# A change to a kernel

A Trainium2 kernel in raw Bass for eight cores. Each change is traced through the code before it is run; then its result is given, and at the end why.

## The inputs

From the reference program:

~~~python
D_MODEL = 1024
BATCH = 2
SEQ = 8192
DEPTH = 1
CHUNK = 64
N_LEFT_CHUNKS = 8
BAND = (N_LEFT_CHUNKS + 1) * CHUNK
MIX_WIDTH = D_MODEL
CONV_WIDTH = MIX_WIDTH // 2
ATTN_WIDTH = MIX_WIDTH - CONV_WIDTH
HEAD_DIM = 64
N_HEADS = ATTN_WIDTH // HEAD_DIM
CONV_KERNEL = 31
MAX_REL = 128
D_FF = 2816
FFN_CONV_KERNEL = 3
IN_COLS = 2 * CONV_WIDTH + 3 * ATTN_WIDTH
EPS = 1e-6
NEG_INF = -1e30
kernel_name = "chunk_causal_conformer_hybrid_block"
def setup_inputs(seed: int = 0) -> dict:
    key = jax.random.key(seed)
    ks = jax.random.split(key, 20)
    L = DEPTH
    nrm = jax.random.normal
    f32 = jnp.float32
    return {
        "x": nrm(ks[0], (BATCH, SEQ, D_MODEL), f32),
        "norm_mix_pre": 1.0 + 0.05 * nrm(ks[1], (L, D_MODEL), f32),
        "w_in": nrm(ks[2], (L, D_MODEL, IN_COLS), f32) * D_MODEL ** -0.5,
        "conv_dw_w": nrm(ks[3], (L, CONV_KERNEL, CONV_WIDTH), f32) * CONV_KERNEL ** -0.5,
        "conv_dw_b": 0.01 * nrm(ks[4], (L, CONV_WIDTH), f32),
        "conv_ln_g": 1.0 + 0.05 * nrm(ks[5], (L, CONV_WIDTH), f32),
        "conv_ln_b": 0.01 * nrm(ks[6], (L, CONV_WIDTH), f32),
        "rel_bias": 0.5 * nrm(ks[7], (L, N_HEADS, 2 * MAX_REL + 1), f32),
        "w_out": nrm(ks[8], (L, MIX_WIDTH, D_MODEL), f32) * MIX_WIDTH ** -0.5,
        "norm_mix_post": 1.0 + 0.05 * nrm(ks[9], (L, D_MODEL), f32),
        "norm_ffn_pre": 1.0 + 0.05 * nrm(ks[10], (L, D_MODEL), f32),
        "w_up": nrm(ks[11], (L, D_MODEL, 2 * D_FF), f32) * D_MODEL ** -0.5,
        "ffn_dw_w": nrm(ks[12], (L, FFN_CONV_KERNEL, 2 * D_FF), f32) * FFN_CONV_KERNEL ** -0.5,
        "ffn_dw_b": 0.01 * nrm(ks[13], (L, 2 * D_FF), f32),
        "w_down": nrm(ks[14], (L, D_FF, D_MODEL), f32) * D_FF ** -0.5,
        "norm_ffn_post": 1.0 + 0.05 * nrm(ks[15], (L, D_MODEL), f32),
    }
~~~

## The kernel

This version passes the check below. Parts that the changes do not touch are left out, as marked.

~~~python
import itertools
import numpy as np
from contextlib import ExitStack
import concourse.bass as bass
import concourse.mybir as mybir
from concourse.bass_utils import run_bass_kernel_spmd
F32 = mybir.dt.float32
BF16 = mybir.dt.bfloat16
AF = mybir.ActivationFunctionType
ALU = mybir.AluOpType
D = 1024
NT = 21
NQ = 17
OWN = 2048
DFF = 2816
EPS = 1e-6
NB = 53200
NH = 260
NO = 257
QL = 32
class Waiter:
    def __init__(self, eng):
        self.eng = eng
        self.passed = {}
    def wait_ge(self, sem, n):
        if n > 0 and self.passed.get(sem.name, 0) < n:
            self.eng.wait_ge(sem, n)
            self.passed[sem.name] = n
def plan_projections():
    jobs, count, flip = [], {"act": 0, "dve": 0}, 0
    for g, kinds in ((0, "kkkkvvvv"), (1, "kkkkqqqqv"), (2, "kkkkqqqqvvvv")):
        seen = {"k": 0, "q": 0, "v": 0}
        for kind in kinds:
            copies = []
            for _ in range(2 if (g, kind) == (0, "k") else 1):
                eng = ("dve", "act")[flip % 2]
                flip += 1
                count[eng] += 1
                copies.append((eng, count[eng]))
            jobs.append((g, kind, seen[kind], copies))
            seen[kind] += 1
    return jobs, count, flip
STEPS = [(g, hp, pk) for g in range(2, 6) for hp in range(4) for pk in range(5)]
NS = len(STEPS)
NP = NS // 2
PACKS = [[(0, 0, 1), (5, 1, 3)], [(1, 0, 2), (6, 2, 2)], [(2, 0, 3), (7, 3, 1)], [(3, 0, 4)], [(4, 0, 4)]]
NEAR = [(slice(0, 3), 0, 3), (slice(1, 4), 0, 3), (slice(2, 4), 0, 2), (slice(0, 4, 3), 2, 2), (slice(0, 2), 1, 2)]
class Copy:
    def __init__(self, bank, eng, job):
        self.bank, self.eng, self.job, self.n = bank, eng, job, None
VALUES = ((0, 1), (2, 3), (4,), (5, 6, 7), (8, 9))
DVE_JOBS = (18, 20, 23, 25, 28, 30)
CENTERED = {0: [0], 1: [1], 4: [2], 6: [3], 9: [4], 11: [5], 14: [6], 16: [7]}
SCALED = {2: [0, 1], 7: [2, 3], 12: [4, 5], 17: [6, 7]}
TANH = {18: 0, 20: 1, 21: 2, 23: 3, 25: 4, 26: 5, 28: 6, 30: 7}
FIRST_OUT = {35: 0, 36: 1, 37: 2, 38: 3}
SWISH = {19: 0, 21: 1, 22: 2, 24: 3, 26: 4, 27: 5, 29: 6, 31: 7}
Z_STORE = {2: 0, 7: 1, 12: 2, 17: 3}
Z_LOAD = {4: 0, 9: 1, 14: 2, 19: 3}
# ... lines 60 to 73 left out
ORDER = list(range(5, 17)) + [4] + list(range(17, 21)) + [0, 1, 2, 3]
GROUP0 = {0: 0, 1: 4, 2: 5, 3: 9, 4: 13, 5: 17}
def plan_glu():
    out = []
    def block(g, c, h, inside=(), behind=()):
        out.extend([("gate", (g, c, h)), ("sig", (g, c, h))])
        out.extend(inside)
        out.extend([("val", (g, c, h)), ("mul", (g, c, h))])
        out.extend(behind)
    T, Q, U, C, W = [lambda i, k=k: (k, i) for k in ("tile", "square", "norm", "cast", "wqkv")]
# ... lines 84 to 113 left out
GLU = plan_glu()
BLOCK = {}
MIX = {}
# ... lines 117 to 121 left out
N_BLOCK, N_MIX = len(BLOCK), len(MIX)
def tokens(g, h):
    if g == 1:
        return 96, 32
    return (0, 512) if h is None else (256 * h, 256)
E_AT = {3: 0, 5: 1, 7: 2, 11: 3, 13: 4, 15: 5, 17: 6, 19: 7}
HALO_SCORE = {19: 0, 21: 1, 23: 2, 25: 3}
HALO_AV = {21: 0, 23: 1, 25: 2, 27: 3}
SEQ = [(H, j, iv) for H in range(2) for j in range(22) for iv in range(2)]
NRING, PF = 8, 6
def build_program():
    nc = bass.Bass("TRN2", target_bir_lowering=False)
    dr = lambda name, shape, dt=F32, kind="ExternalInput": nc.dram_tensor(name, shape, dt, kind=kind).ap()
    xw = dr("xw", [NT * 128, D])
    flag_d = dr("flag", [128, 1])
    w_glu_d = dr("w_glu", [128, 8 * 1024])
    w_qkv_d = dr("w_qkv", [D, 1536])
# ... lines 139 to 151 left out
    h1s = nc.dram_tensor("h1s", [OWN, D], F32).ap()
    scr1 = nc.dram_tensor("scr1", [4, 128, 8, NH], BF16).ap()
    scr2 = nc.dram_tensor("scr2", [4, 8, 128, NO], F32).ap()
    with ExitStack() as es:
        big = es.enter_context(nc.sbuf_tensor("big", [128, NB], F32))
        PS = es.enter_context(nc.psum_tensor("ps", [128, 8, 512], F32))
        sem = lambda name: es.enter_context(nc.semaphore(name))
        sems = lambda name, n: [sem("%s%d" % (name, i)) for i in range(n)]
        def view(off, shape, dt):
            n = int(np.prod(shape))
            nb = n * (4 if dt == F32 else 2)
            assert off % 4 == 0 and nb % 4 == 0 and off + nb <= NB * 4, (off, nb)
            ap = big[:, off // 4:(off + nb) // 4]
            if dt != F32:
                ap = ap.bitcast(dt)
            if len(shape) == 2:
                ap = ap.rearrange("p (a b) -> p a b", a=shape[0])
            elif len(shape) == 3:
                ap = ap.rearrange("p (a b c) -> p a b c", a=shape[0], b=shape[1])
            return ap
# ... lines 172 to 175 left out
        gbB = view(5120, [1024], F32)
# ... lines 177 to 183 left out
        def newstats(n):
            i = cols[0]
            cols[0] += n
            assert cols[0] <= 448
            return [stat[:, i + k:i + k + 1] for k in range(n)]
# ... lines 189 to 196 left out
        ss2, ms2, rs2 = newstats(NQ), newstats(NQ), newstats(NQ)
        ss3, ms3, rs3 = newstats(NQ), newstats(NQ), newstats(NQ)
        ss4, ms4, rs4 = newstats(17), newstats(17), newstats(16)
        E = view(12288, [8, 4, 128], BF16)
        kT = view(28672, [4, 13 * 128], BF16)
# ... lines 202 to 206 left out
        T = [view(64000 + i * 5120, [20, 16, 8], BF16) for i in range(4)]
        hin = view(84480, [4, 8, NH], BF16)
        conv_outT = view(74240, [4, OWN], BF16)
        attn_outT = view(90752, [4, OWN], BF16)
        attn_h = view(107136, [4, 32], BF16)
        conv_h = view(12264, [4, 2], BF16)
# ... lines 213 to 220 left out
        uT = {2: view(124800, [8, 512], BF16), 1: view(132992, [8, 128], BF16), 0: view(135040, [8, 512], BF16)}
        for i in range(3):
            uT[3 + i] = view(176256 + i * 8192, [8, 512], BF16)
        W_qkv = view(151680, [8, 1536], BF16)
# ... lines 225 to 234 left out
        ones = view(60032, [128], F32)[0:1, :]
        g_row = gbB[0:1, :]
        wst = [view(o, [1024], F32) for o in (84480, 88576, 92672, 96768, 100864, 80384, 143232, 147328)]
        W_out = view(176256, [8, 1024], BF16)
        xt4 = [view(o, [1024], F32) for o in (151680, 155776, 159872, 116352, 120448)]
        h1r4 = [view(o, [1024], F32) for o in (163968, 168064, 172160, 201472)]
        ub4 = [view(108160 + i * 2048, [1024], BF16) for i in range(3)]
        junk4 = view(114304, [1024], BF16)
        u2T = view(12288, [8, 2052], BF16)
        W_down = view(45184, [22, 1024], BF16)
        act_T = view(90240, [22, 1024], BF16)
        wring = [view(135296 + i * 2048, [8, 128], BF16) for i in range(NRING)]
        tA = [view(176256 + i * 4224, [1026], F32) for i in range(3)]
# ... lines 248 to 258 left out
        psb = lambda b: PS[:, b, :]
        psb16 = lambda b: PS[:, b, :].bitcast(BF16)
        two = lambda ap: ap.rearrange("p (a b) -> p a b", a=2)
        group_of = lambda w: 0 if w < 4 else (1 if w == 4 else 2 + (w - 5) // 4)
        def tile_dst(i):
            w = ORDER[i]
            g = group_of(w)
            j = w - GROUP0[g]
            return uT[g][:, :, j * 128:(j + 1) * 128]
# ... lines 268 to 271 left out
        d_xu, d_h1w, d_wup, d_wdown = sems("d_xu", 5), sems("d_h1w", 4), sems("d_wup", NRING), sem("d_wdown")
        d_at = sems("d_at", 4)
# ... lines 274 to 277 left out
        wo_first, wo_mm, tr2, up_mm, dn_mm = sem("wo_first"), sem("wo_mm"), sem("tr2"), sem("up_mm"), sem("dn_mm")
        warmed, sq1, cp1, sig, cpa, expE = sem("warmed"), sem("sq1"), sem("cp1"), sem("sig"), sem("cpa"), sem("expE")
        hexp, csq, lnst, pexp, tanh_s = sem("hexp"), sem("csq"), sem("lnst"), sem("pexp"), sem("tanh_s")
        sq2, sq3, cp2, xs_cp, ta_s, gelu_s, sq4 = sem("sq2"), sem("sq3"), sem("cp2"), sem("xs_cp"), sem("ta_s"), sem("gelu_s"), sem("sq4")
        ones_set, gain_cp, idb, u1, wg_cast, glu = sem("ones_set"), sem("gain_cp"), sem("idb"), sem("u1"), sem("wg_cast"), sem("glu")
        cpd, T_set, far_neg, E_mask, hmul, hrec, hnorm, hcopy = sem("cpd"), sem("T_set"), sem("far_neg"), sem("E_mask"), sem("hmul"), sem("hrec"), sem("hnorm"), sem("hcopy")
        cadd, cbf, var_s, centered, scaled, reord = sem("cadd"), sem("cbf"), sem("var_s"), sem("centered"), sem("scaled"), sem("reord")
        pmul, orec, onorm = sem("pmul"), sem("orec"), sem("onorm")
        gmul2, h1_s, u2_s, tap1, tap0, ffmul, omul, oadd = sem("gmul2"), sem("h1_s"), sem("u2_s"), sem("tap1"), sem("tap0"), sem("ffmul"), sem("omul"), sem("oadd")
        nh1_set, mean1, rstd1, vones, vflag, halved, affine = sem("nh1_set"), sem("mean1"), sem("rstd1"), sem("vones"), sem("vflag"), sem("halved"), sem("affine")
        mean2, rstd2, mean3, rstd3, mean4, rstd4, edge_s = sem("mean2"), sem("rstd2"), sem("mean3"), sem("rstd3"), sem("mean4"), sem("rstd4"), sem("edge_s")
        seq_b, count, flip = plan_projections()
        copies_b = dict(count)
        jobs = plan_attention(count)
        in_kv = {}
        for c in jobs.values():
            in_kv[c.job] = c
        of_copy = {"act": cpa, "dve": cpd}
        job_i = {}
        for g in (3, 4, 5):
            for j in range(4):
                job_i[(g, "v", j)] = len(job_i) + 1
            for c in range(4):
                job_i[(g, "k", c)] = len(job_i) + 1
                job_i[(g, "q", c)] = len(job_i) + 1
        pair = lambda i: 2 * ((i + 1) % 3)
        rows = lambda i: 128 if i else 2
        PU = [PS[:, 3 * i:3 * i + 3, :] for i in range(2)]
        PU2 = [PS[:, 2 * i:2 * i + 2, :] for i in range(3)]
        PD = PS[:, 6:8, :]
        down_bank = lambda tile: 6 if tile % 2 == 0 else 2
        h1w_count = lambda i: 16 * (i // 4 + (1 if i % 4 else 0))
        fill_cols = lambda H: (3, 0, 342) if H == 0 else (2, 2, 512)
        tail_at = {2 * k: NQ + k for k in range(7)}
        multiplied = lambda i: (wo_first, 1) if i == 1 else (wo_mm, max(i, 1))
        def copy_parts(job):
            g, kind, j = job
            if kind == "v":
                return V1[:, slot_of(GROUP0[g] + j), :, 0:64], lambda b: psb(b).rearrange("p (h d) -> p h d", h=8)
            if kind == "k":
                s = slot_of(GROUP0[g]) * 128
                n = 128 if g == 1 else 512
                return kT[:, j, s:s + n], lambda b: psb(b)[:, :n]
            if g == 1:
                return qh[:, j, :], lambda b: psb(b)[:, :QL]
            return qT[g % 2][:, j, :], lambda b: psb(b)[:, :]
        block_bank = {}
        job_bank, halo_bank, hav_bank = {}, {}, {}
# ... lines 326 to 332 left out
            if n in HALO_AV:
                hav_bank[HALO_AV[n]] = next(turn)
        HALO_OUT_BANK = next(turn)
        def b_copy(n, x):
            g, kind, j, _ = seq_b[n - 1]
            if (g, kind) == (0, "k"):
                return (kT[:, j, 0:384], psb(job_bank[n])[:, 128:512]) if x else (kT[:, j, 12 * 128:13 * 128], psb(job_bank[n])[:, 0:128])
            dst, src = copy_parts((g, kind, j))
            return dst, src(job_bank[n])
        def pe_program():
            pe, at = nc.tensor, Waiter(nc.tensor)
            free = {}
            ring = [0]
            def take_bank():
                b = ring[0] % 6
                ring[0] += 1
                if b in free:
                    at.wait_ge(*free[b])
                return b
            def tile_transposes(i):
                ub, pt = ubr[i % 4], psb16(6 + i % 2)
                at.wait_ge(u1, i + 1)
                at.wait_ge(idb, 1)
                at.wait_ge(cp1, i - 1)
                for k in range(8):
                    ins = pe.transpose(out=pt[:, k * 128:(k + 1) * 128], in_=ub[:, k * 128:(k + 1) * 128], identity=ident_b)
                ins.then_inc(tr1, 1)
# ... lines 360 to 382 left out
            for n, (g, kind, j, cs) in enumerate(seq_b, 1):
                at.wait_ge(cp1, tiles_of[g])
                b = take_bank()
                for k in range(8):
                    if kind == "v":
                        ins = pe.matmul(psb(b), lhsT=uT[g][:, k, j * 128:(j + 1) * 128], rhs=W_qkv[:, k, 1024:1536], start=(k == 0), stop=(k == 7))
                    else:
                        lo, N = (96, QL) if (g, kind) == (1, "q") else (0, 128 if g == 1 else 512)
                        col = j * 128 + (512 if kind == "k" else 0)
                        ins = pe.matmul(psb(b)[:, :N], lhsT=W_qkv[:, k, col:col + 128], rhs=uT[g][:, k, lo:lo + N], start=(k == 0), stop=(k == 7))
                ins.then_inc(qkv_mm, 1)
                eng, m = cs[-1]
                free[b] = made[(g, kind, j)] = (of_copy[eng], m)
                if n in HALO_SCORE:
                    hp = HALO_SCORE[n]
                    for key in ((0, "k", hp), (1, "k", hp), (1, "q", hp)):
                        at.wait_ge(*made[key])
                    hb = [take_bank(), take_bank()]
                    for x in range(5):
                        kk = slot_of(4 - x) * 128
                        for hh in range(2):
                            p0 = hh * 64
                            ins = pe.matmul(psb(hb[hh])[:, x * QL:(x + 1) * QL], lhsT=kT[p0:p0 + 64, hp, kk:kk + 128], rhs=qh[p0:p0 + 64, hp, :],
                                            start=(x == 0), stop=(x == 4), skip_group_check=True)
# ... lines 407 to 410 left out
                if n in HALO_AV:
# ... lines 412 to 414 left out
                    at.wait_ge(*made[(1, "v", 0)])
                    at.wait_ge(vflag, 2)
                    at.wait_ge(hmul, 2 * hp + 2)
                    b, px = take_bank(), pT_h[hp % 2]
# ... lines 419 to 431 left out
            def channel_sums(u):
                at.wait_ge(cp1, NT)
                at.wait_ge(cbf, u + 1)
                at.wait_ge(csq, 2 * u + 2)
                for j in range(2):
                    blk = 2 * u + j
                    for bank, src in ((6, cb_ring[u % 3]), (7, csq_ring[u % 3])):
                        ins = pe.matmul(psb(bank)[:, :NO], lhsT=smat, rhs=src[:, j, :], start=(blk == 0), stop=(blk == 31))
                ins.then_inc(sums_mm, 1)
# ... lines 441 to 460 left out
            def take_gen(c):
                if c.bank in held:
                    at.wait_ge(of_copy[held[c.bank].eng], held[c.bank].n)
                else:
                    at.wait_ge(csq, 32)
                held[c.bank] = c
            def job_block(c):
                g, kind, j = c.job
                take_gen(c)
                for k in range(8):
                    if kind == "v":
                        lhs, rhs = uT[g][:, k, j * 128:(j + 1) * 128], W_qkv[:, k, 1024:1536]
                    else:
                        col = j * 128 + (512 if kind == "k" else 0)
                        lhs, rhs = W_qkv[:, k, col:col + 128], uT[g][:, k, 0:512]
                    ins = pe.matmul(psb(c.bank), lhsT=lhs, rhs=rhs, start=(k == 0), stop=(k == 7))
                ins.then_inc(job_mm, 1)
            def kv_ready(g, kind, j):
                if g == 2:
                    at.wait_ge(*made[(g, kind, j)])
                else:
                    c = in_kv[(g, kind, j)]
                    at.wait_ge(of_copy[c.eng], c.n)
            def score(s):
                g, hp, pk = STEPS[s]
                if s < 2:
                    at.wait_ge(csq, 32)
                kv_ready(g, "k", hp)
                kv_ready(g, "q", hp)
                at.wait_ge(pexp, s - 1)
                pp = PS[:, 2 * (s % 2):2 * (s % 2) + 2, :]
                segs = PACKS[pk]
                o = 0
                for x, (j, i0, ni) in enumerate(segs):
                    kk = slot_of(GROUP0[g] - 4 + j) * 128
                    for hh in range(2):
                        p0 = hh * 64
                        ins = pe.matmul(pp[:, hh, o:o + ni * 128], lhsT=kT[p0:p0 + 64, hp, kk:kk + 128], rhs=qT[g % 2][p0:p0 + 64, hp, i0 * 128:(i0 + ni) * 128],
                                        start=(x == 0), stop=(x == len(segs) - 1), skip_group_check=True)
                    o += ni * 128
                ins.then_inc(sc_mm, 1)
# ... lines 502 to 522 left out
            def first_out_quarter(n):
                half = 1 - n // 2
                if n == 0:
                    at.wait_ge(d_wout, 128)
                    at.wait_ge(reord, 12)
                    for c in range(4):
                        at.wait_ge(d_at[c], 64)
                at.wait_ge(of_copy[held[pair(1) + half].eng], held[pair(1) + half].n)
                for k in range(4 * (n % 2), 4 * (n % 2) + 4):
                    src = (conv_outT if k < 4 else attn_outT)[:, k % 4, 0:128]
                    ins = pe.matmul(psb(pair(1) + half), lhsT=src, rhs=W_out[:, k, half * 512:(half + 1) * 512], start=(k == 0), stop=(k == 7))
                if n == 3:
                    ins.then_inc(wo_first, 1)
            score(0)
            score(1)
            job_block(jobs[-1])
            for P in range(NP):
# ... lines 540 to 546 left out
                for x in VALUES[P % 5]:
                    values(10 * (P // 5) + x)
            at.wait_ge(d_wout, 128)
            at.wait_ge(reord, 12)
            at.wait_ge(hcopy, 1)
            def out_tile(i):
                at.wait_ge(gmul2, i - 2)
                if i:
                    for c in range(4):
                        at.wait_ge(d_at[c], 64 * ((i - 1) // 4 + 1))
                m = rows(i)
                for half in range(2):
                    for k in range(8):
                        if i:
                            src = (conv_outT if k < 4 else attn_outT)[:, k % 4, 128 * (i - 1):128 * i]
                        else:
                            src = conv_h[:, k, :] if k < 4 else attn_h[:, k - 4, QL - 2:QL]
                        ins = pe.matmul(psb(pair(i) + half)[0:m, :], lhsT=src, rhs=W_out[:, k, half * 512:(half + 1) * 512], start=(k == 0), stop=(k == 7))
                ins.then_inc(wo_mm, 1)
            def ffn_transposes(i):
                m = rows(i)
                ub, pt = ub4[i % 3][0:m, :], psb16(6 + i % 2)
                if i < 2:
                    at.wait_ge(onorm, 16)
                at.wait_ge(u2_s, i + 1)
                at.wait_ge(cp2, i - 1)
                for k in range(8):
                    ins = pe.transpose(out=pt[:, k * 128:k * 128 + m], in_=ub[:, k * 128:(k + 1) * 128], identity=ident_b[0:m, 0:m])
                ins.then_inc(tr2, 1)
            for t in range(NQ):
                if t >= 6:
                    ffn_transposes(t - 6)
                if t != 1:
                    out_tile(t)
            def up_block(si):
                H, j, iv = SEQ[si]
                nv, m0, mw = fill_cols(H)
                wr = wring[si % NRING]
                at.wait_ge(d_wup[si % NRING], 16 * (si // NRING + 1))
                at.wait_ge(cp2, 9 if H == 0 else 17)
                if H == 0:
                    pu = PU[si % 2]
                    at.wait_ge(ta_s, si - 1)
                else:
                    pu = PU2[(0, 2, 1)[(si - 44) % 3]]
                    at.wait_ge(ta_s, si - 2)
                    if si == 46:
                        at.wait_ge(omul, 8)
                for k, v in [(k, v) for v in range(nv) for k in range(8)] if si < 2 else [(k, v) for k in range(8) for v in range(nv)]:
                    if si < 2 and k == 0:
                        at.wait_ge(gmul2, (15, 15, 16, 16, 17, 17)[3 * si + v])
                    c0 = 1024 * H + m0 + mw * v
                    ins = pe.matmul(pu[:, v, 0:mw], lhsT=wr[:, k, :], rhs=u2T[:, k, c0:c0 + mw], start=(k == 0), stop=(k == 7))
                ins.then_inc(up_mm, 1)
# ... lines 601 to 623 left out
        def act_program():
            act, at = nc.scalar, Waiter(nc.scalar)
            def square1(i):
                at.wait_ge(d_x[i % 8], 16 * (i // 8 + 1))
                at.wait_ge(sq1, i)
                act.activation(out=junk1, in_=xring[i % 8], func=AF.Square, accum_out=ss1[i]).then_inc(sq1, 1)
            def tile_copy(i):
                at.wait_ge(tr1, i + 1)
                act.copy(out=tile_dst(i), in_=psb16(6 + i % 2).rearrange("p (k t) -> p k t", k=8)).then_inc(cp1, 1)
            def sigmoid(what):
                g, c, h = what
                N, n = tokens(g, h)[1], MIX[what]
                at.wait_ge(glu_mm, BLOCK["gate", what])
                at.wait_ge(glu, n - 2)
                act.activation(out=sigr[n % 2][:, :N], in_=psb(block_bank["gate", what])[:, :N], func=AF.Sigmoid).then_inc(sig, 1)
# ... lines 639 to 688 left out
            def copy_out(c):
                dst, src = copy_parts(c.job)
                at.wait_ge(job_mm, job_i[c.job])
                g, kind, _ = c.job
                at.wait_ge(av_mm if kind == "v" else sc_mm, 20 * (g - 3))
                act.copy(out=dst, in_=src(c.bank)).then_inc(cpa, 1)
            def exp_step(s):
                at.wait_ge(sc_mm, s + 1)
                at.wait_ge(av_mm, s - 4)
                act.activation(out=pT_ring[s % 5], in_=PS[:, 2 * (s % 2):2 * (s % 2) + 2, :], func=AF.Exp, scale=0.125).then_inc(pexp, 1)
            def tanh_half(i):
                cc, q = divmod(i, 2)
                at.wait_ge(affine, cc + 1)
                at.wait_ge(scaled, 8)
                at.wait_ge(reord, (0, 0, 1, 3, 4, 6, 7, 9)[i])
                act.activation(out=tanh_b[q], in_=zst[cc].rearrange("p (r n) -> p r n", r=8)[:, 4 * q:4 * q + 4, :], func=AF.Tanh).then_inc(tanh_s, 1)
            for P in range(-1, NP):
                for s in (2 * P + 2, 2 * P + 3):
                    if s < NS:
                        exp_step(s)
                if P == -1:
                    at.wait_ge(var_s, 3)
                    act.activation(out=var, in_=var, func=AF.Ln).then_inc(lnst, 1)
                    at.wait_ge(lnst, 2)
                    act.activation(out=var, in_=var, func=AF.Exp, scale=-0.5).then_inc(lnst, 1)
                if P in jobs and jobs[P].eng == "act":
                    copy_out(jobs[P])
                if P in TANH:
                    tanh_half(TANH[P])
                if P == 30:
                    at.wait_ge(u1, NT)
                    act.dma_start(out=gbA, in_=gvec_d[2:3, :].partition_broadcast(128)).then_inc(d_gain2, 16)
                    act.dma_start(out=gbB, in_=gvec_d[1:2, :].partition_broadcast(128)).then_inc(d_gain2, 16)
            def ffn_copy(i):
                at.wait_ge(tr2, i + 1)
                ptv = psb16(6 + i % 2).rearrange("p (k t) -> p k t", k=8)
                if i >= 1:
                    act.copy(out=u2T[:, :, 2 + 128 * (i - 1):2 + 128 * i], in_=ptv).then_inc(cp2, 1)
                else:
                    act.activation(out=u2T[:, :, 0:2], in_=ptv[:, :, 0:2], func=AF.Identity, scale=flag).then_inc(cp2, 1)
            def square2(i):
                m = rows(i)
                at.wait_ge(*multiplied(i))
                at.wait_ge(sq3, i - 2)
                at.wait_ge(sq2, i)
                act.activation(out=two(junk4[0:m, :]), in_=PS[0:m, pair(i):pair(i) + 2, :], func=AF.Square, accum_out=ss2[i][0:m, :]).then_inc(sq2, 1)
            def square3(i):
                m = rows(i)
                at.wait_ge(h1_s, i + 1)
                at.wait_ge(sq2, min(i + 3, NQ))
                at.wait_ge(sq3, i)
                act.activation(out=junk4[0:m, :], in_=h1r4[i % 4][0:m, :], func=AF.Square, accum_out=ss3[i][0:m, :]).then_inc(sq3, 1)
            def out_step(t):
                if 0 <= t - 7 < NQ:
                    ffn_copy(t - 7)
                if 0 <= t - 1 < NQ - 1:
                    square2(t - 1)
                if 0 <= t - 3 < NQ:
                    square3(t - 3)
# ... lines 748 to 750 left out
            def gelu(si):
                H, j, iv = SEQ[si]
                at.wait_ge(tap0, si + 1)
                if si == 0:
                    at.wait_ge(wo_mm, NQ - 1)
                if si == 16:
                    at.wait_ge(tr2, NQ)
                    at.wait_ge(h1_s, NQ)
                    at.wait_ge(sq3, NQ)
                act.activation(out=act_T[:, j, :], in_=tA[si % 3][:, 2:1026], func=AF.Gelu_apprx_tanh).then_inc(gelu_s, 1)
            def square4(tile):
                at.wait_ge(dn_mm, 2 * tile + 2)
                at.wait_ge(sq4, tile)
                if tile == 0:
                    at.wait_ge(d_h1w[1], h1w_count(13))
                    at.wait_ge(u2_s, NQ)
                act.activation(out=junkF, in_=PS[:, down_bank(tile):down_bank(tile) + 2, :].rearrange("p a b -> p (a b)"), func=AF.Square, accum_out=ss4[tile]).then_inc(sq4, 1)
# ... lines 768 to 802 left out
        def dve_program():
            dve, at = nc.vector, Waiter(nc.vector)
            def normalise1(i):
                at.wait_ge(rstd1, i + 1)
                at.wait_ge(gain_cp, 1)
                at.wait_ge(tr1, i - 3)
                dve.scalar_tensor_tensor(out=ubr[i % 4], in0=xring[i % 8], scalar=rs1[i], in1=gbA, op0=ALU.mult, op1=ALU.mult).then_inc(u1, 1)
            def glu_mul(what):
                g, c, h = what
                (lo, N), n = tokens(g, h), MIX[what]
                n0 = 0 if g == 1 else 4 + 64 * (g - 2) + lo // 8
                at.wait_ge(sig, n)
                at.wait_ge(glu_mm, BLOCK["val", what])
                dve.tensor_tensor(out=hglu[:, c, :, n0:n0 + N // 8], in0=psb(block_bank["val", what])[:, :N].rearrange("p (n s) -> p s n", s=8),
                                  in1=sigr[n % 2][:, :N].rearrange("p (n s) -> p s n", s=8), op=ALU.mult).then_inc(glu, 1)
# ... lines 818 to 830 left out
            def build_T(k):
                if k < 4:
                    at.wait_ge(d_taps, 48)
                    at.wait_ge(wg_cast, 8)
                else:
                    at.wait_ge(conv_mm, 2 * (k - 4) + 2)
                dve.tensor_tensor(out=T[k % 4], in0=wsh[:, k * 20:(k + 1) * 20, :].unsqueeze(2).to_broadcast([128, 20, 16, 8]),
                                  in1=mexp.unsqueeze(1).to_broadcast([128, 20, 16, 8]), op=ALU.mult).then_inc(T_set, 1)
# ... lines 839 to 889 left out
            def center(q):
                z = cf[q // 2][:, 4 * (q % 2):4 * (q % 2) + 4, :]
                dve.tensor_tensor(out=z, in0=z, in1=mean.unsqueeze(1).to_broadcast([128, 4, NO]), op=ALU.subtract).then_inc(centered, 1)
            def scale(q):
                z = cf[q // 2][:, 4 * (q % 2):4 * (q % 2) + 4, :]
                at.wait_ge(lnst, 3)
                at.wait_ge(centered, q + 1)
                dve.tensor_tensor(out=z, in0=z, in1=var.unsqueeze(1).to_broadcast([128, 4, NO]), op=ALU.mult).then_inc(scaled, 1)
            def swish(i):
                cc, q = divmod(i, 2)
                cv = conv_outT[:, cc, :].rearrange("p (n r) -> p n r", r=8)[:, :, 4 * q:4 * q + 4]
                th = tanh_b[q].rearrange("p r n -> p n r")
                y = zst[cc].rearrange("p (r n) -> p n r", r=8)[:, :, 4 * q:4 * q + 4]
                at.wait_ge(tanh_s, i + 1)
                dve.scalar_tensor_tensor(out=cv, in0=th[:, 1:NO, :], scalar=1.0, in1=y[:, 1:NO, :], op0=ALU.add, op1=ALU.mult).then_inc(reord, 1)
                if q:
                    dve.scalar_tensor_tensor(out=conv_h[:, cc, :].unsqueeze(1), in0=th[:, 0:1, 2:4], scalar=1.0, in1=y[:, 0:1, 2:4], op0=ALU.add,
                                             op1=ALU.mult).then_inc(reord, 1)
            def copy_out(c):
                dst, src = copy_parts(c.job)
                at.wait_ge(job_mm, job_i[c.job])
                g, kind, _ = c.job
                at.wait_ge(av_mm if kind == "v" else sc_mm, 20 * (g - 3))
                dve.tensor_copy(out=dst, in_=src(c.bank)).then_inc(cpd, 1)
            def out_norm(s):
                g, hp, pk = STEPS[s]
                ov = PS[:, 6:8, 0:260].rearrange("p h (n d) -> p h n d", n=4)
                rd = rden.rearrange("p (h n) -> p h n", h=2).unsqueeze(3)
                n = 4 * (g - 2) + hp
                at.wait_ge(av_mm, s + 1)
                at.wait_ge(onorm, n)
                dve.reciprocal(out=rd, in_=ov[:, :, :, 64:65]).then_inc(orec, 1)
                at.wait_ge(orec, n + 1)
                at.wait_ge(d_at[hp], 64 * (g - 2))
                dve.tensor_tensor(out=attn_tok[:, :, 2 * hp * 64:(2 * hp + 2) * 64].rearrange("p n (h d) -> p h n d", h=2), in0=ov[:, :, :, 0:64],
                                  in1=rd.to_broadcast([128, 2, 4, 64]), op=ALU.mult).then_inc(onorm, 1)
            at.wait_ge(cadd, 16)
            at.wait_ge(expE, 8)
            for P in range(-1, NP):
# ... lines 929 to 936 left out
                for s in (2 * P + 2, 2 * P + 3):
                    if s < NS:
# ... lines 939 to 942 left out
                        pb = pb[:, :, blocks_of, :]
                        dve.tensor_tensor(out=pb, in0=pb, in1=E[:, 2 * hp:2 * hp + 2, e0:e0 + ne, :], op=ALU.mult).then_inc(pmul, 1)
                if P in jobs and jobs[P].eng == "dve":
                    copy_out(jobs[P])
            out_norm(NS - 1)
            def gain_mul(i):
                m = rows(i)
                at.wait_ge(sq2, i + 1)
                at.wait_ge(d_gain2, 32)
                if i >= 5:
                    at.wait_ge(d_h1w[i % 4], h1w_count(i - 4))
                at.wait_ge(sq3, i - 3)
                at.wait_ge(u2_s, i - 3)
                dve.tensor_tensor(out=two(h1r4[i % 4][0:m, :]), in0=PS[0:m, pair(i):pair(i) + 2, :], in1=two(gbB[0:m, :]), op=ALU.mult).then_inc(gmul2, 1)
            def add_x(i):
                m = rows(i)
                h1 = h1r4[i % 4][0:m, :]
                at.wait_ge(rstd2, i + 1)
                at.wait_ge(gmul2, i + 1)
                at.wait_ge(d_xu[i % 5], 16 * (i // 5 + 1))
                dve.scalar_tensor_tensor(out=h1, in0=h1, scalar=rs2[i][0:m, :], in1=xt4[i % 5][0:m, :], op0=ALU.mult, op1=ALU.add).then_inc(h1_s, 1)
            def normalise2(i):
                m = rows(i)
                at.wait_ge(rstd3, i + 1)
                at.wait_ge(tr2, i - 2)
                dve.scalar_tensor_tensor(out=ub4[i % 3][0:m, :], in0=h1r4[i % 4][0:m, :], scalar=rs3[i][0:m, :], in1=gbA[0:m, :],
                                         op0=ALU.mult, op1=ALU.mult).then_inc(u2_s, 1)
            def out_step(t):
                if 0 <= t - 1 < NQ - 1:
                    gain_mul(t - 1)
                if 0 <= t - 2 < NQ:
                    add_x(t - 2)
                if 0 <= t - 4 < NQ:
                    normalise2(t - 4)
# ... lines 977 to 979 left out
            def ff_mul(si):
                H, j, iv = SEQ[si]
                at.wait_ge(gelu_s, 22 * H + j + 1)
                at.wait_ge(tap0, si + 1)
                dve.tensor_tensor(out=act_T[:, j, :], in0=act_T[:, j, :], in1=tA[si % 3][:, 2:1026], op=ALU.mult).then_inc(ffmul, 1)
# ... lines 985 to 1028 left out
        def pool_program():
            pool, at = nc.gpsimd, Waiter(nc.gpsimd)
            def rstd(ss, ms, rs, squares, means, done, i, m=128):
                at.wait_ge(squares, i + 1)
                pool.tensor_scalar(out=ms[i][0:m, :], in0=ss[i][0:m, :], scalar1=1.0 / D, scalar2=EPS, op0=ALU.mult, op1=ALU.add).then_inc(means, 1)
                at.wait_ge(nh1_set, 1)
                at.wait_ge(means, i + 1)
                pool.tensor_tensor(out=rs[i][0:m, :], in0=ms[i][0:m, :], in1=nh1[0:m, :], op=ALU.pow).then_inc(done, 1)
            pool.memset(nh1, -0.5).then_inc(nh1_set, 1)
            for kind, what in GLU:
                if kind == "square":
                    rstd(ss1, ms1, rs1, sq1, mean1, rstd1, what)
                elif kind == "wqkv":
                    pool.dma_start(out=W_qkv[:, what, :], in_=w_qkv_v[:, what, :]).then_inc(d_wqkv, 16)
                elif kind == "taps":
                    pool.dma_start(out=wsh, in_=wsh_d.rearrange("p (a b) -> p a b", b=8)).then_inc(d_taps, 16)
                    pool.dma_start(out=mexp, in_=mexp_d.rearrange("p (a b) -> p a b", b=8)).then_inc(d_taps, 16)
                    pool.dma_start(out=smat, in_=smat_d).then_inc(d_taps, 16)
            at.wait_ge(d_const, 64)
            pool.tensor_scalar(out=nfar, in0=cfar, scalar1=-1.0, scalar2=None, op0=ALU.mult).then_inc(far_neg, 1)
            at.wait_ge(u1, NT)
            at.wait_ge(tr1, NT)
            at.wait_ge(glu, N_MIX)
            pool.memset(V1[:, :, :, 64:65], 1.0).then_inc(vones, 1)
            at.wait_ge(d_const, 64)
            at.wait_ge(vones, 1)
            for a, b in ((0, 4), (12, 13)):
                pool.tensor_scalar(out=V1[:, a:b, :, 64:65], in0=V1[:, a:b, :, 64:65], scalar1=flag, scalar2=1e-30,
                                   op0=ALU.mult, op1=ALU.max).then_inc(vflag, 1)
            at.wait_ge(glu_mm, N_BLOCK)
            pool.memset(E[:, :, 0:4:3, :], 1.0).then_inc(E_mask, 1)
            at.wait_ge(E_mask, 1)
            pool.memset(E[0:64, :, 0:4:3, 64:128], 0.0).then_inc(E_mask, 1)
            pool.tensor_scalar(out=half_ln, in0=cvt[:, 32:40], scalar1=0.5, scalar2=None, op0=ALU.mult).then_inc(halved, 1)
            at.wait_ge(av_mm, 20)
            at.wait_ge(vflag, 2)
            pool.memset(V1[:, 0:4, :, 64:65], 1.0).then_inc(vones, 1)
            at.wait_ge(halved, 1)
            for cc in range(4):
                at.wait_ge(d_zld[cc], 16)
                pool.tensor_scalar(out=zst[cc], in0=zst[cc], scalar1=half_ln[:, cc:cc + 1], scalar2=half_ln[:, 4 + cc:5 + cc], op0=ALU.mult, op1=ALU.add).then_inc(affine, 1)
            at.wait_ge(job_mm, 24)
            for k in range(8):
                pool.dma_start(out=W_out[:, k, :], in_=w_out_v[:, k, :]).then_inc(d_wout, 16)
            def out_step(t):
                if 0 <= t - 1 < NQ - 1:
                    rstd(ss2, ms2, rs2, sq2, mean2, rstd2, t - 1, rows(t - 1))
                if 0 <= t - 3 < NQ:
                    rstd(ss3, ms3, rs3, sq3, mean3, rstd3, t - 3, rows(t - 3))
            def load_wup(si):
                H, j, iv = SEQ[si]
                cbk = (22 + j) if iv else j
                at.wait_ge(up_mm, si - NRING + 1)
                pool.dma_start(out=wring[si % NRING], in_=w_up_v[:, :, cbk * 128:(cbk + 1) * 128]).then_inc(d_wup[si % NRING], 16)
# ... lines 1083 to 1115 left out
        def sp_program():
            sp, at = nc.sync, Waiter(nc.sync)
            def load_x(i):
                w = ORDER[i]
                at.wait_ge(u1, i - 7)
                sp.dma_start(out=xring[i % 8], in_=xw[w * 128:(w + 1) * 128, :]).then_inc(d_x[i % 8], 16)
            def load_wg(i):
                sp.dma_start(out=wst[i], in_=w_glu_d[:, i * 1024:(i + 1) * 1024]).then_inc(d_wg[i], 16)
# ... lines 1124 to 1143 left out
            def transpose_out(q):
                g, c = 2 + q // 4, q % 4
                at.wait_ge(onorm, q + 1)
                for n in range(4):
                    sp.dma_start_transpose(out=attn_outT[:, c, 512 * (g - 2) + 128 * n:512 * (g - 2) + 128 * (n + 1)],
                                           in_=attn_tok[:, n, c * 128:(c + 1) * 128]).then_inc(d_at[c], 16)
            for P in range(NP):
                if P >= 3 and P % 5 == 3:
# ... lines 1152 to 1154 left out
                if P in Z_STORE:
                    cc = Z_STORE[P]
                    at.wait_ge(scaled, 2 * cc + 2)
                    sp.dma_start(out=scr2[cc].rearrange("b q n -> q b n"), in_=cf[cc]).then_inc(d_zst[cc], 16)
                if P in Z_LOAD:
                    cc = Z_LOAD[P]
                    at.wait_ge(d_zst[cc], 16)
                    sp.dma_start(out=zst[cc].rearrange("p (r n) -> p r n", r=8), in_=scr2[cc].rearrange("b (c r) n -> (b c) r n", r=8)).then_inc(d_zld[cc], 16)
            def load_x2(i):
                m = rows(i)
                src = xw[640 + 128 * (i - 1):640 + 128 * i, :] if i else xw[638:640, :]
                at.wait_ge(h1_s, i - 4)
                sp.dma_start(out=xt4[i % 5][0:m, :], in_=src).then_inc(d_xu[i % 5], 16)
            def store_h1(i):
                at.wait_ge(h1_s, i + 1)
                sp.dma_start(out=h1s[(i - 1) * 128:i * 128, :], in_=h1r4[i % 4]).then_inc(d_h1w[i % 4], 16)
            at.wait_ge(job_mm, 36)
            load_x2(0)
            load_x2(1)
            at.wait_ge(reord, 12)
            transpose_out(15)
            for t in range(NQ + 7):
                if t + 2 < NQ:
                    load_x2(t + 2)
                if 1 <= t - 2 < NQ:
                    store_h1(t - 2)
            at.wait_ge(h1_s, NQ)
            for tile in range(16):
                at.wait_ge(oadd, tile - 1)
                at.wait_ge(d_h1w[(tile + 1) % 4], h1w_count(tile + 1))
                sp.dma_start(out=h1f[tile % 2], in_=h1s[tile * 128:(tile + 1) * 128, :]).then_inc(d_h1r[tile % 2], 16)
                if tile < 15:
                    at.wait_ge(oadd, tile + 1)
                    sp.dma_start(out=out_d[tile * 128:(tile + 1) * 128, :], in_=ot[tile % 2]).then_inc(d_out[tile % 2], 16)
            at.wait_ge(oadd, 16)
            sp.dma_start(out=out_d[15 * 128:16 * 128, 0:512], in_=ot[1][:, 0:512]).then_inc(d_outl[0], 16)
            at.wait_ge(d_out[0], 16 * 8)
            at.wait_ge(d_out[1], 16 * 7)
# ... lines 1193 to 1200 left out
_CACHE = {}
# ... lines 1202 to 1242 left out
        lo = s - 640
# ... lines 1244 to 1260 left out
~~~

## The check

Each version is built for the chip and then run in the instruction-level simulator with its race detector on. The run must end, and the outputs must be finite and agree with the reference within bounds. A version can fail by a data race, a semaphore race, a deadlock, NaN or inf, wrong values, a read of memory that it has not written, or a refusal by the build. The simulator fills memory that was never written with NaN and refuses most reads of bytes that still belong to an earlier tile.

## Change 1, to the kernel above

~~~diff
--- before.py
+++ after.py
@@ -129,6 +129,7 @@
 HALO_AV = {21: 0, 23: 1, 25: 2, 27: 3}
 SEQ = [(H, j, iv) for H in range(2) for j in range(22) for iv in range(2)]
 NRING, PF = 8, 6
+HALO = 1
 def build_program():
     nc = bass.Bass("TRN2", target_bir_lowering=False)
     dr = lambda name, shape, dt=F32, kind="ExternalInput": nc.dram_tensor(name, shape, dt, kind=kind).ap()
@@ -238,6 +239,7 @@
         W_out = view(176256, [8, 1024], BF16)
         xt4 = [view(o, [1024], F32) for o in (151680, 155776, 159872, 116352, 120448)]
         h1r4 = [view(o, [1024], F32) for o in (163968, 168064, 172160, 201472)]
+        halo_raw = h1r4[3][0:2, :]
         ub4 = [view(108160 + i * 2048, [1024], BF16) for i in range(3)]
         junk4 = view(114304, [1024], BF16)
         u2T = view(12288, [8, 2052], BF16)
@@ -283,8 +285,8 @@
         cpd, T_set, far_neg, E_mask, hmul, hrec, hnorm, hcopy = sem("cpd"), sem("T_set"), sem("far_neg"), sem("E_mask"), sem("hmul"), sem("hrec"), sem("hnorm"), sem("hcopy")
         cadd, cbf, var_s, centered, scaled, reord = sem("cadd"), sem("cbf"), sem("var_s"), sem("centered"), sem("scaled"), sem("reord")
         pmul, orec, onorm = sem("pmul"), sem("orec"), sem("onorm")
-        gmul2, h1_s, u2_s, tap1, tap0, ffmul, omul, oadd = sem("gmul2"), sem("h1_s"), sem("u2_s"), sem("tap1"), sem("tap0"), sem("ffmul"), sem("omul"), sem("oadd")
-        nh1_set, mean1, rstd1, vones, vflag, halved, affine = sem("nh1_set"), sem("mean1"), sem("rstd1"), sem("vones"), sem("vflag"), sem("halved"), sem("affine")
+        hraw, gmul2, h1_s, u2_s, tap1, tap0, ffmul, omul, oadd = sem("hraw"), sem("gmul2"), sem("h1_s"), sem("u2_s"), sem("tap1"), sem("tap0"), sem("ffmul"), sem("omul"), sem("oadd")
+        kzero, nh1_set, mean1, rstd1, vones, vflag, halved, affine = sem("kzero"), sem("nh1_set"), sem("mean1"), sem("rstd1"), sem("vones"), sem("vflag"), sem("halved"), sem("affine")
         mean2, rstd2, mean3, rstd3, mean4, rstd4, edge_s = sem("mean2"), sem("rstd2"), sem("mean3"), sem("rstd3"), sem("mean4"), sem("rstd4"), sem("edge_s")
         seq_b, count, flip = plan_projections()
         copies_b = dict(count)
@@ -300,16 +302,17 @@
             for c in range(4):
                 job_i[(g, "k", c)] = len(job_i) + 1
                 job_i[(g, "q", c)] = len(job_i) + 1
-        pair = lambda i: 2 * ((i + 1) % 3)
-        rows = lambda i: 128 if i else 2
+        pair = lambda i: (4, 2)[i] if i < 2 else 2 * ((i + 1) % 3)
+        rows = lambda i: 2 if i == HALO else 128
+        tile_at = lambda i: (1, 0)[i] if i < 2 else i
         PU = [PS[:, 3 * i:3 * i + 3, :] for i in range(2)]
         PU2 = [PS[:, 2 * i:2 * i + 2, :] for i in range(3)]
         PD = PS[:, 6:8, :]
         down_bank = lambda tile: 6 if tile % 2 == 0 else 2
-        h1w_count = lambda i: 16 * (i // 4 + (1 if i % 4 else 0))
+        h1w_count = lambda i: 16 * (i // 4 + (0 if i % 4 == HALO else 1))
         fill_cols = lambda H: (3, 0, 342) if H == 0 else (2, 2, 512)
         tail_at = {2 * k: NQ + k for k in range(7)}
-        multiplied = lambda i: (wo_first, 1) if i == 1 else (wo_mm, max(i, 1))
+        multiplied = lambda i: (wo_mm, i) if i else (wo_first, 1)
         def copy_parts(job):
             g, kind, j = job
             if kind == "v":
@@ -336,7 +339,7 @@
         def b_copy(n, x):
             g, kind, j, _ = seq_b[n - 1]
             if (g, kind) == (0, "k"):
-                return (kT[:, j, 0:384], psb(job_bank[n])[:, 128:512]) if x else (kT[:, j, 12 * 128:13 * 128], psb(job_bank[n])[:, 0:128])
+                return (kT[:, j, 0:384], psb(job_bank[n])[:, 128:512]) if x else (kT[:, j, 12 * 128 + 64:13 * 128], psb(job_bank[n])[:, 64:128])
             dst, src = copy_parts((g, kind, j))
             return dst, src(job_bank[n])
         def pe_program():
@@ -387,9 +390,9 @@
                     if kind == "v":
                         ins = pe.matmul(psb(b), lhsT=uT[g][:, k, j * 128:(j + 1) * 128], rhs=W_qkv[:, k, 1024:1536], start=(k == 0), stop=(k == 7))
                     else:
-                        lo, N = (96, QL) if (g, kind) == (1, "q") else (0, 128 if g == 1 else 512)
+                        lo, N = (96, QL) if (g, kind) == (1, "q") else (64 if g == 0 else 0, (448, 128, 512)[g])
                         col = j * 128 + (512 if kind == "k" else 0)
-                        ins = pe.matmul(psb(b)[:, :N], lhsT=W_qkv[:, k, col:col + 128], rhs=uT[g][:, k, lo:lo + N], start=(k == 0), stop=(k == 7))
+                        ins = pe.matmul(psb(b)[:, lo % 96:lo % 96 + N], lhsT=W_qkv[:, k, col:col + 128], rhs=uT[g][:, k, lo:lo + N], start=(k == 0), stop=(k == 7))
                 ins.then_inc(qkv_mm, 1)
                 eng, m = cs[-1]
                 free[b] = made[(g, kind, j)] = (of_copy[eng], m)
@@ -397,6 +400,7 @@
                     hp = HALO_SCORE[n]
                     for key in ((0, "k", hp), (1, "k", hp), (1, "q", hp)):
                         at.wait_ge(*made[key])
+                    at.wait_ge(kzero, 1)
                     hb = [take_bank(), take_bank()]
                     for x in range(5):
                         kk = slot_of(4 - x) * 128
@@ -527,10 +531,10 @@
                     at.wait_ge(reord, 12)
                     for c in range(4):
                         at.wait_ge(d_at[c], 64)
-                at.wait_ge(of_copy[held[pair(1) + half].eng], held[pair(1) + half].n)
+                at.wait_ge(of_copy[held[pair(0) + half].eng], held[pair(0) + half].n)
                 for k in range(4 * (n % 2), 4 * (n % 2) + 4):
                     src = (conv_outT if k < 4 else attn_outT)[:, k % 4, 0:128]
-                    ins = pe.matmul(psb(pair(1) + half), lhsT=src, rhs=W_out[:, k, half * 512:(half + 1) * 512], start=(k == 0), stop=(k == 7))
+                    ins = pe.matmul(psb(pair(0) + half), lhsT=src, rhs=W_out[:, k, half * 512:(half + 1) * 512], start=(k == 0), stop=(k == 7))
                 if n == 3:
                     ins.then_inc(wo_first, 1)
             score(0)
@@ -550,18 +554,19 @@
             at.wait_ge(reord, 12)
             at.wait_ge(hcopy, 1)
             def out_tile(i):
-                at.wait_ge(gmul2, i - 2)
-                if i:
-                    for c in range(4):
-                        at.wait_ge(d_at[c], 64 * ((i - 1) // 4 + 1))
-                m = rows(i)
+                at.wait_ge(gmul2, 2 if i == 3 else i - 2)
+                for c in range(4):
+                    at.wait_ge(d_at[c], 64 * ((i - 1) // 4 + 1))
                 for half in range(2):
                     for k in range(8):
-                        if i:
-                            src = (conv_outT if k < 4 else attn_outT)[:, k % 4, 128 * (i - 1):128 * i]
-                        else:
-                            src = conv_h[:, k, :] if k < 4 else attn_h[:, k - 4, QL - 2:QL]
-                        ins = pe.matmul(psb(pair(i) + half)[0:m, :], lhsT=src, rhs=W_out[:, k, half * 512:(half + 1) * 512], start=(k == 0), stop=(k == 7))
+                        src = (conv_outT if k < 4 else attn_outT)[:, k % 4, 128 * (i - 1):128 * i]
+                        ins = pe.matmul(psb(pair(i) + half), lhsT=src, rhs=W_out[:, k, half * 512:(half + 1) * 512], start=(k == 0), stop=(k == 7))
+                ins.then_inc(wo_mm, 1)
+            def halo_tile():
+                for k in range(8):
+                    src = conv_h[:, k, :] if k < 4 else attn_h[:, k - 4, QL - 2:QL]
+                    for j in range(4):
+                        ins = pe.matmul(PS[32 * j:32 * j + 2, pair(HALO), 0:256], lhsT=src, rhs=W_out[:, k, j * 256:(j + 1) * 256], start=(k == 0), stop=(k == 7))
                 ins.then_inc(wo_mm, 1)
             def ffn_transposes(i):
                 m = rows(i)
@@ -576,7 +581,9 @@
             for t in range(NQ):
                 if t >= 6:
                     ffn_transposes(t - 6)
-                if t != 1:
+                if t == HALO:
+                    halo_tile()
+                elif t:
                     out_tile(t)
             def up_block(si):
                 H, j, iv = SEQ[si]
@@ -722,16 +729,17 @@
             def ffn_copy(i):
                 at.wait_ge(tr2, i + 1)
                 ptv = psb16(6 + i % 2).rearrange("p (k t) -> p k t", k=8)
-                if i >= 1:
-                    act.copy(out=u2T[:, :, 2 + 128 * (i - 1):2 + 128 * i], in_=ptv).then_inc(cp2, 1)
+                if i != HALO:
+                    act.copy(out=u2T[:, :, 2 + 128 * (tile_at(i) - 1):2 + 128 * tile_at(i)], in_=ptv).then_inc(cp2, 1)
                 else:
                     act.activation(out=u2T[:, :, 0:2], in_=ptv[:, :, 0:2], func=AF.Identity, scale=flag).then_inc(cp2, 1)
             def square2(i):
                 m = rows(i)
-                at.wait_ge(*multiplied(i))
+                at.wait_ge(*((hraw, 4) if i == HALO else multiplied(i)))
                 at.wait_ge(sq3, i - 2)
                 at.wait_ge(sq2, i)
-                act.activation(out=two(junk4[0:m, :]), in_=PS[0:m, pair(i):pair(i) + 2, :], func=AF.Square, accum_out=ss2[i][0:m, :]).then_inc(sq2, 1)
+                src = two(halo_raw) if i == HALO else PS[:, pair(i):pair(i) + 2, :]
+                act.activation(out=two(junk4[0:m, :]), in_=src, func=AF.Square, accum_out=ss2[i][0:m, :]).then_inc(sq2, 1)
             def square3(i):
                 m = rows(i)
                 at.wait_ge(h1_s, i + 1)
@@ -947,13 +955,18 @@
             out_norm(NS - 1)
             def gain_mul(i):
                 m = rows(i)
+                if i == HALO:
+                    at.wait_ge(wo_mm, 1)
+                    for j in range(4):
+                        dve.tensor_copy(out=halo_raw[:, j * 256:(j + 1) * 256], in_=PS[32 * j:32 * j + 2, pair(HALO), 0:256]).then_inc(hraw, 1)
                 at.wait_ge(sq2, i + 1)
                 at.wait_ge(d_gain2, 32)
-                if i >= 5:
+                if i >= 4:
                     at.wait_ge(d_h1w[i % 4], h1w_count(i - 4))
                 at.wait_ge(sq3, i - 3)
                 at.wait_ge(u2_s, i - 3)
-                dve.tensor_tensor(out=two(h1r4[i % 4][0:m, :]), in0=PS[0:m, pair(i):pair(i) + 2, :], in1=two(gbB[0:m, :]), op=ALU.mult).then_inc(gmul2, 1)
+                src = two(halo_raw) if i == HALO else PS[:, pair(i):pair(i) + 2, :]
+                dve.tensor_tensor(out=two(h1r4[i % 4][0:m, :]), in0=src, in1=two(gbB[0:m, :]), op=ALU.mult).then_inc(gmul2, 1)
             def add_x(i):
                 m = rows(i)
                 h1 = h1r4[i % 4][0:m, :]
@@ -1049,6 +1062,7 @@
             at.wait_ge(u1, NT)
             at.wait_ge(tr1, NT)
             at.wait_ge(glu, N_MIX)
+            pool.memset(kT[:, :, 12 * 128:12 * 128 + 64], 0.0).then_inc(kzero, 1)
             pool.memset(V1[:, :, :, 64:65], 1.0).then_inc(vones, 1)
             at.wait_ge(d_const, 64)
             at.wait_ge(vones, 1)
@@ -1162,12 +1176,12 @@
                     sp.dma_start(out=zst[cc].rearrange("p (r n) -> p r n", r=8), in_=scr2[cc].rearrange("b (c r) n -> (b c) r n", r=8)).then_inc(d_zld[cc], 16)
             def load_x2(i):
                 m = rows(i)
-                src = xw[640 + 128 * (i - 1):640 + 128 * i, :] if i else xw[638:640, :]
+                src = xw[638:640, :] if i == HALO else xw[640 + 128 * (tile_at(i) - 1):640 + 128 * tile_at(i), :]
                 at.wait_ge(h1_s, i - 4)
                 sp.dma_start(out=xt4[i % 5][0:m, :], in_=src).then_inc(d_xu[i % 5], 16)
             def store_h1(i):
                 at.wait_ge(h1_s, i + 1)
-                sp.dma_start(out=h1s[(i - 1) * 128:i * 128, :], in_=h1r4[i % 4]).then_inc(d_h1w[i % 4], 16)
+                sp.dma_start(out=h1s[(tile_at(i) - 1) * 128:tile_at(i) * 128, :], in_=h1r4[i % 4]).then_inc(d_h1w[i % 4], 16)
             at.wait_ge(job_mm, 36)
             load_x2(0)
             load_x2(1)
@@ -1176,12 +1190,13 @@
             for t in range(NQ + 7):
                 if t + 2 < NQ:
                     load_x2(t + 2)
-                if 1 <= t - 2 < NQ:
+                if 0 <= t - 2 < NQ and t - 2 != HALO:
                     store_h1(t - 2)
             at.wait_ge(h1_s, NQ)
             for tile in range(16):
                 at.wait_ge(oadd, tile - 1)
-                at.wait_ge(d_h1w[(tile + 1) % 4], h1w_count(tile + 1))
+                i = tile + 1 if tile else 0
+                at.wait_ge(d_h1w[i % 4], h1w_count(i))
                 sp.dma_start(out=h1f[tile % 2], in_=h1s[tile * 128:(tile + 1) * 128, :]).then_inc(d_h1r[tile % 2], 16)
                 if tile < 15:
                     at.wait_ge(oadd, tile + 1)
~~~

### Trace

1. Hunks in order.
- `HALO = 1`; `halo_raw` = rows 0:2 of `h1r4[3]` (bytes 201472 to 205568). New semaphores `hraw` and `kzero`.
- `pair`, `rows`, `tile_at`, `h1w_count`, `multiplied`: tile index 0 becomes the first full tile and index 1 the two-row halo.
- `b_copy` and the group-0 k projection: 448 columns, PSUM columns 64:512, and kT slot 12 filled only from column 64. The halo score waits on `kzero`.
- `first_out_quarter` uses `pair(0)`. `out_tile` loses the halo branch. `halo_tile` writes four quadrants of bank 2.
- `ffn_copy`, `square2`, `gain_mul`: reindexed, with four DVE copies for the halo.
- Pool: memset of kT. SP: `load_x2`, `store_h1` and the reload wait are reindexed.

2. Does the narrowed k projection fill what is read? For (0,"k") lo=64, N=448 and `lo % 96` = 64, so PSUM columns 64:512 come from tokens 64:512. For (1,"q") lo=96 gives 0; otherwise lo=0. The copies read 64:128 and 128:512, so unwritten columns 0:64 are not read. kT slot 12 columns 0:64 come from `pool.memset(kT[:, :, 12 * 128:12 * 128 + 64], 0.0)`, disjoint from 12*128+64 onward.

3. Is the zero the right value? The halo queries are tokens 96 to 127 of tile 4, that is chunk 9, whose band is chunks 1 to 9. Chunk 0 is exactly the zeroed 64 keys. `E[0:64, :, 0:4:3, 64:128]` is zeroed for late queries. The halo multiply's lines are left out, but a correct result already required chunk 0 masked; a zero key gives a finite score under that mask. The main steps start at tile 5-4=1, so tile 0 is not among their keys.

4. Is the memset ordered against earlier owners and the reader? Pool first waits `u1` NT, `tr1` NT and `glu` N_MIX. The last implies both blocks of every GLU product finished, since `glu_mul` waits `sig` and the val block. Views around 28672 are partly left out, but these waits retire the normalising, transposing and gating readers. PE waits `kzero` 1 at the n=19 score. Pool needs nothing from that score beforehand, so there is no cycle.

5. Tile counts. `halo_tile` raises `wo_mm` to 1, `out_tile(2)` to 2, `out_tile(16)` to 16. `multiplied(i)` gives (wo_mm,i), and tile 0 uses `wo_first`. `gelu` waits NQ-1=16, which is reached.

6. PSUM pairs. pair(0)=4, pair(1)=2, pair(2)=0, pair(3)=2, pair(4)=4, pair(5)=0. `out_tile(3)` reuses bank 2 and waits `gmul2` 2, which follows the halo copies. `out_tile(4)` waits 2, past tile 0. `out_tile(5)` waits 3, past tile 2. `out_tile(16)` waits 14, past tile 13. `square2` readers are covered because `gain_mul(i)` waits `sq2` i+1. All pairs are freed in time.

7. Could four open groups in bank 2 erase one another? Outputs begin at partitions 0, 32, 64, 96 and each starts at k=0. The Trainium skill's PSUM page states that the clear covers the bank times the quadrants written, and that groups in different quadrants are independent. For k=1..7 each adds to its own quadrant. Two output rows at a column-tile start match the TensorE page's column placement. `skip_group_check` is absent here, unlike in `score`, where groups share quadrants; how the group check sees separate quadrants is not printed, so some risk remains.

8. Is the single increment enough? It sits on k=7, j=3. The TensorE page says matmuls complete in program order, so `wo_mm` 1 covers all four quadrants. Each DVE copy reads fp32 PSUM at a quadrant start and writes SBUF rows 0:2, columns 256j onward: four disjoint pieces of 1024. Same-width slices of `W_out` make column j*256 agree.

9. Is `halo_raw` read stale? ACT waits `hraw` 4 and writes ss2[1]. DVE's own read comes after `at.wait_ge(sq2, 2)`, which cannot pass before ACT saw all four copies. The same-engine read after write is therefore closed through ACT. Shapes are [2,2,512] on all operands, both SBUF inputs starting at partition 0.

10. Does `halo_raw` collide with `h1r4[3]` uses? `gain_mul(3)` writes it at t=4; it waits `sq2` 4, and DVE's add_x(1) at t=3 has waited `gmul2` 2, so both readers have finished. Earlier owners at 201472 are in left-out views. The first write now occurs at t=2, after `wo_mm` 1, `sq2` 1, and DVE's own attention work. PE's attention reads precede `halo_tile`, and ACT's precede square2(0). uT[5] ends at 200832. Nothing printed reaches the address.

11. Circular wait at t=2? DVE issues the copies before waiting `sq2` 2; ACT's square2(1) waits `hraw` 4 and `sq2` 1; PE's halo waits on neither. It advances.

12. Stores. Slot 0 holds 0,4,8,12,16; h1w_count(0)=16, (4)=32, (16)=80. Slot 1 holds 5,9,13; (5)=16, (13)=48. Slots 2 and 3 start at 16. `gain_mul(4)` now waits slot 0 for 16; `gain_mul(5)` needs 0, and its slot is protected by `sq3` 2 and `u2_s` 2. Can store 4 help satisfy the reload's 16? Store 4 needs `h1_s` 5, hence `gain_mul(4)`, which already waited for 16, so no mixed count exists.

13. Loads and transposes. load_x2(0) takes xw 640:768 into xt4[0]; load_x2(1) takes 638:640. Both follow `job_mm` 36, the last W_qkv use (3 groups of 12). ffn_transposes(1) has m=2 in bank 7: two-element runs, even and 4-byte aligned. ffn_copy(0) writes u2T columns 2:130, and ffn_copy(1) writes 0:2. Copies 0..8 still cover columns up to 1026, so `cp2` 9 holds. `store_h1(0)` writes h1s rows 0:128; index 1 is skipped.

14. Other places. `first_out_quarter` still targets banks 4 and 5. The waits `d_wout`, `reord` and `hcopy` remain before `halo_tile`, so conv_h and attn_h exist. Removing the `if i:` in `out_tile` loses nothing, as indices start at 2. The left-out final SP waits could carry a literal for `d_h1w`; nothing printed shows one.

15. Weighing: no certain or possible fault follows from the printed lines. The riskiest new access is the early reuse of `h1r4[3]` as `halo_raw`, closed by `sq2` 2 for the read and `sq2` 4 for the later overwrite; next are the quadrant groups in bank 2. The forecast is that the version should pass.

Verdict before the run: it passes the check (chance of passing: 83 in 100).

### Result

The version passed the check. It also gave the right result on a Trainium2 chip.

## Why change 1 passed

A near version failed with a data race:

~~~text
RaceCondition: Single-core race (core 0)
WRITE(big) without proper synchronization with prior op READ(big) which is DVE instruction #285, but this WRITE is only synchronized with DVE instructions through #284.
Prior Instruction I-7916 : DVE TensorTensor out=[dt.float32@big_set+42016:[[53200, 2], [1, 1024]]] in=[dt.float32@big_set+43040:[[53200, 2], [1, 1024]], dt.float32@big_set+1280:[[53200, 2], [1, 1024]]] op=AluOpType.mult  update:S[gmul2]++1
Current Instruction I-7922 : DVE TensorTensor out=[dt.float32@big_set+43040:[[53200, 128], [1, 1024]]] in=[dt.float32@ps_set:[[4096, 128], [1, 1024]], dt.float32@big_set+1280:[[53200, 128], [1, 1024]]] op=AluOpType.mult  update:S[gmul2]++1
~~~

From that version to this one:

~~~diff
--- before.py
+++ after.py
@@ -240,5 +240,5 @@
         xt4 = [view(o, [1024], F32) for o in (151680, 155776, 159872, 116352, 120448)]
         h1r4 = [view(o, [1024], F32) for o in (163968, 168064, 172160, 201472)]
-        halo_raw = h1r4[2][0:2, :]
+        halo_raw = h1r4[3][0:2, :]
         ub4 = [view(108160 + i * 2048, [1024], BF16) for i in range(3)]
         junk4 = view(114304, [1024], BF16)
~~~

The easiest place to break is the reuse of `halo_raw` as a ring slot. `gain_mul(1)` reads it on DVE and its own increment takes `gmul2` to 2.

In the near version `halo_raw` is `h1r4[2]`, which `gain_mul(2)` overwrites. The message's operands fit: the reader writes offset 42016 (byte 168064, `h1r4[1]`) and reads 43040 (byte 172160, `h1r4[2]`); the writer writes 43040 on 128 partitions. Before that write DVE waits `sq2` 3. `square2(2)` needs `wo_mm` 2, and `out_tile(2)` waits `gmul2` 0. `add_x(0)`, issued between the two, waits for `gmul2` only up to 1, and its waits on `rstd2` 1 and `d_xu[0]` do not cover `gain_mul(1)` either. Instruction #284 is likely the last `hraw` copy, seen through `sq2`.

With `h1r4[3]` the overwriter is `gain_mul(3)`. Ahead of it in DVE's queue, `add_x(1)` runs `at.wait_ge(gmul2, i + 1)`, which is `gmul2` 2. A second chain agrees: `sq2` 4 needs `wo_mm` 3, and `out_tile(3)` waits `gmul2` 2. ACT's read is covered by `sq2` as well.

The deciding rule, from the message, is that DVE program order alone does not order a write after an earlier DVE read.

The trace in hindsight. The forecast was right. Step 10 decided it: it names `gain_mul(3)` as the next writer and `add_x(1)`'s `gmul2` 2 as the wait that retires the DVE reader. Step 15 cites `sq2` 4 for the overwrite; recounted, that holds too, through `wo_mm` 3 and `out_tile(3)`. 

The pass settles for the simulator the open doubts of step 7 (four groups in bank 2 without `skip_group_check`), step 3 (the left-out halo mask), step 10 (earlier owners of bytes 201472 onward) and step 14 (a literal in the left-out SP waits). Steps 3, 10 and 14 rested partly on left-out lines, as did step 4's account of earlier owners near byte 28672 and step 6's claim that banks were free. The chip run gave the right result as well.

To carry over. When scratch data borrows a ring slot, find the slot's next writer and check that a completion wait covering the scratch's last reader precedes it, even when both run on the same DVE queue.
